# A change to a kernel

A Trainium2 kernel in raw Bass. Each change is traced through the code before it is run; then its result is given, and at the end why.

## The inputs

From the reference program:

~~~python
D_MODEL = 1024
BATCH = 1
SEQ = 256
DEPTH = 1
CHUNK = 64
RNN_WIDTH = 1024
RNN_BLOCKS = 16
RNN_BLOCK_DIM = RNN_WIDTH // RNN_BLOCKS
CONV_WIDTH = 4
LRU_C = 8.0
FOX_HEADS = 16
FOX_HEAD_DIM = 64
FOX_WIDTH = FOX_HEADS * FOX_HEAD_DIM
QUERY_BLOCK = 128
N_BRANCHES = 2
IN_COLS = 2 * RNN_WIDTH + 3 * FOX_WIDTH + FOX_HEADS + N_BRANCHES * D_MODEL
N_EXPERTS = 32
TOP_K = 4
D_FF = 1024
SWIGLU_LIMIT = 7.0
SWIGLU_ALPHA = 1.702
RMS_EPS = 1e-6
kernel_name = "hybrid_rglru_fox_moe_block"
_drawn_inputs = setup_inputs
def setup_inputs(seed: int = 0) -> dict:
    key = jax.random.key(seed)
    ks = jax.random.split(key, 24)
    f32 = jnp.float32
    nrm = lambda k, shape, scale: jax.random.normal(k, shape, f32) * scale
    u = jax.random.uniform(ks[9], (RNN_WIDTH,), f32, 0.9, 0.999)
    sig_l = u ** (1.0 / LRU_C)
    lru_lambda = jnp.log(sig_l) - jnp.log1p(-sig_l)
    return {
        "x": nrm(ks[0], (BATCH, SEQ, D_MODEL), 1.0),
        "g_mix": 1.0 + nrm(ks[1], (D_MODEL,), 0.02),
        "w_in": nrm(ks[2], (D_MODEL, IN_COLS), D_MODEL ** -0.5),
        "conv_w": nrm(ks[3], (CONV_WIDTH, RNN_WIDTH), CONV_WIDTH ** -0.5),
        "conv_b": nrm(ks[4], (RNN_WIDTH,), 0.01),
        "w_rg": nrm(ks[5], (RNN_BLOCKS, RNN_BLOCK_DIM, RNN_BLOCK_DIM), RNN_BLOCK_DIM ** -0.5),
        "b_rg": nrm(ks[6], (RNN_WIDTH,), 0.01),
        "w_ig": nrm(ks[7], (RNN_BLOCKS, RNN_BLOCK_DIM, RNN_BLOCK_DIM), RNN_BLOCK_DIM ** -0.5),
        "b_ig": nrm(ks[8], (RNN_WIDTH,), 0.01),
        "lru_lambda": lru_lambda,
        "b_f": 2.0 + nrm(ks[10], (FOX_HEADS,), 0.1),
        "w_lru_out": nrm(ks[11], (RNN_WIDTH, D_MODEL), RNN_WIDTH ** -0.5),
        "w_fox_out": nrm(ks[12], (FOX_WIDTH, D_MODEL), FOX_WIDTH ** -0.5),
        "w_o": nrm(ks[13], (D_MODEL, D_MODEL), D_MODEL ** -0.5),
        "g_ffn": 1.0 + nrm(ks[14], (D_MODEL,), 0.02),
        "w_router": nrm(ks[15], (D_MODEL, N_EXPERTS), D_MODEL ** -0.5),
        "b_router": nrm(ks[16], (N_EXPERTS,), 0.01),
        "w_gate_up": nrm(ks[17], (N_EXPERTS, D_MODEL, 2 * D_FF), D_MODEL ** -0.5),
        "b_gate_up": nrm(ks[18], (N_EXPERTS, 2 * D_FF), 0.01),
        "w_down": nrm(ks[19], (N_EXPERTS, D_FF, D_MODEL), D_FF ** -0.5),
        "b_down": nrm(ks[20], (N_EXPERTS, D_MODEL), 0.01),
        "g_final": 1.0 + nrm(ks[21], (D_MODEL,), 0.02),
    }
def setup_inputs(seed=0):
    import zlib
    import numpy as np
    out = dict(_drawn_inputs(seed))
    spreads = {}
    factors = {'b_rg': 26.616, 'b_ig': 25.74, 'b_gate_up': 8.0, 'b_down': 8.0, 'g_final': 20.972}
    for name, (base, spread) in spreads.items():
        noise = np.random.default_rng([zlib.crc32(name.encode()), seed]).standard_normal(out[name].shape)
        drawn = base * np.exp(spread * noise) if base else spread * noise
        out[name] = __import__('jax').numpy.asarray(drawn.astype(out[name].dtype))
    for name, factor in factors.items():
        out[name] = (out[name] * factor).astype(out[name].dtype)
    return out
~~~

## The kernel

This version passes the check below. Parts that the changes do not touch are left out, as marked.

~~~python
import math
from contextlib import ExitStack
import numpy as np
import concourse.bass as bass
from concourse import mybir
F32 = mybir.dt.float32
F32R = mybir.dt.float32r
I32 = mybir.dt.int32
ALU = mybir.AluOpType
ACT = mybir.ActivationFunctionType
AX = mybir.AxisListType
P = 128
S, D = 256, 1024
TT = S // P
KT = D // P
HEADS, HD = 16, 64
F_REST, F_ROWS = 96, 112
N_EXP, TOP_K, FF = 32, 4, 1024
CONV = 4
RMS_EPS = 1e-6
LRU_C = 8.0
LIMIT, ALPHA = 7.0, 1.702
MASKED = -1e30
BIG = 3.0e38
CC = 256
CHUNK = 2048
MIX_RING = 8
SLOTS = 64
ROUNDS = S // SLOTS
PAIRS = N_EXP // 2
GU_CHUNKS, DN_CHUNKS = KT, KT // 2
EXP_CHUNKS = GU_CHUNKS + DN_CHUNKS
ALL_CHUNKS = N_EXP * EXP_CHUNKS
C_LRU, C_K, C_Q, C_V, C_LG, C_GL, C_GF, C_WL, C_WF, C_WO = (4 * i for i in range(10))
MIX_CHUNKS = 40
W_IN_COL = {C_LRU: 0, C_K: 3072, C_Q: 2048, C_V: 4096, C_LG: 1024, C_GL: 5136, C_GF: 6160}
F_COL = 5120
assert MIX_CHUNKS % MIX_RING == 0
def together(e0):
    return [(e, c) for lo, hi in ((0, GU_CHUNKS), (GU_CHUNKS, EXP_CHUNKS)) for e in (e0, e0 + 1) for c in range(lo, hi)]
ORDER = together(0) + [(e, c) for e in range(2, N_EXP - 2) for c in range(EXP_CHUNKS)] + together(N_EXP - 2)
PLACE = {ec: q for q, ec in enumerate(ORDER)}
SCRATCH = 1024
N_PLACES = 23
PAIR_AT = [1, 3, 5, 7, 9, 21, 19, 11, 13, 15, 17]
SINGLES = 12
QUAD_AT = [7, 19, 11, 15, 1]
FIRST = [0] + [p + i for p in PAIR_AT for i in range(2)]
QUAD_FROM, QUAD_TO = EXP_CHUNKS * 8, EXP_CHUNKS * (N_EXP - 4)
def plan():
    loads = [(h, 1, FIRST[h % N_PLACES]) for h in range(N_PLACES + 1 + SINGLES)]
    for turn, h in enumerate(range(N_PLACES + 1 + SINGLES, QUAD_FROM, 2)):
        loads.append((h, 2, PAIR_AT[(turn + SINGLES // 2) % len(PAIR_AT)]))
    for turn, h in enumerate(range(QUAD_FROM, ALL_CHUNKS, 4)):
        p = QUAD_AT[turn % len(QUAD_AT)]
        loads += [(h, 4, p)] if h < QUAD_TO else [(h, 2, p), (h + 2, 2, p + 2)]
    h, _, p = loads.pop()
    return loads + [(h, 1, p), (h + 1, 1, p + 1)]
LOADS = plan()
BY_HALVES = range(N_PLACES - 4, N_PLACES)
AFTER, COUNT, LOAD_OF, PLACE_OF, TOTAL = [], [], {}, {}, [0] * N_PLACES
_last = {}
for _i, (_h, _n, _p) in enumerate(LOADS):
    AFTER.append(max((_last.get(_p + _m, -1) for _m in range(_n))))
    TOTAL[_p] += 2 if _i in BY_HALVES else 1
    COUNT.append(TOTAL[_p])
    for _m in range(_n):
        _last[_p + _m] = _h + _m
        LOAD_OF[_h + _m], PLACE_OF[_h + _m] = _i, _p + _m
EARLY = {20: 0, 24: 1, 32: 2, 36: 3}
NVEC = 72
V_GMIX, V_CONVW, V_CONVB, V_BRG, V_BIG, V_LAM, V_GFFN = 0, 8, 40, 48, 56, 64, 72
def hybrid_block(nc, x, g_mix, w_in, conv_w, conv_b, w_rg, b_rg, w_ig, b_ig, lru_lambda, b_f,
                 w_lru_out, w_fox_out, w_o, g_ffn, w_router, b_router, w_gate_up, b_gate_up,
                 w_down, b_down, g_final, out):
    ctx = ExitStack()
    with ctx:
        def sb(name, shape, dt=F32):
            return ctx.enter_context(nc.sbuf_tensor(name, shape, dt))
        def bank(name):
            return ctx.enter_context(nc.psum_tensor(name, [P, 512], F32))
        def sem(name):
            return ctx.enter_context(nc.semaphore(name))
        def alias(name, shape, dt, at):
            return nc.alloc_sbuf_tensor_at(name, shape, dt, offset=at)
        BUF = 4 * CHUNK
        PADDED = 4 * KT * (S + CONV - 1)
# ... lines 88 to 90 left out
        def take(n=BUF):
            at = where[0]
            where[0] += n
            return at
        def room(name, n):
            sb(name, [P, n // 4])
            return nc.sbuf_base - n
# ... lines 98 to 112 left out
        XC = alias("XC", [P, KT, S], F32, xc_at)
        r_at, i_at = at["r"], at["i"]
        R = alias("R", [P, KT, S], F32, r_at)
        I = alias("I", [P, KT, S], F32, i_at)
        y_hi = alias("y_hi", [P, KT, S], F32R, r_at)
        y_lo = alias("y_lo", [P, KT, S], F32R, i_at)
        LG = alias("LG", [P, KT, S], F32, lg_at)
        Q = alias("Q", [P, KT, S], F32, q_at)
        K = alias("K", [P, KT, S], F32, k_at)
        V = alias("V", [P, TT, D], F32, v_at)
        gl_at = take()
        GL = alias("GL", [P, KT, S], F32, gl_at)
        GF = alias("GF", [P, KT, S], F32, lp_at)
        probs_at = room("probs", 2 * 4 * 2 * 3 * P)
        L = alias("L", [P, 2, 3 * P], F32, probs_at)
        PT = alias("PT", [P, 2, 3 * P], F32, probs_at + 4 * 2 * 3 * P)
# ... lines 129 to 149 left out
        def flat(t):
            return t[:, :, :].rearrange("p a b -> p (a b)")
# ... lines 152 to 165 left out
        def as_read(t):
            return t.rearrange("q t (m i n) -> q t m i n", m=2, i=4)
# ... lines 168 to 170 left out
        slot = [alias(f"slot{i}", [P, CHUNK], F32, p) for i, p in enumerate(place_at)]
# ... lines 172 to 176 left out
        def strips(c):
            return as_read(x2)[:, :, c // 2, :, c % 2 * 64:c % 2 * 64 + 64]
        def h2T_at(k):
            return x_sb[:, k % 2, k // 2 * S:(k // 2 + 1) * S] if k < KT - 2 else h2T_tail[:, k % 2, :]
# ... lines 181 to 191 left out
        actT = gate.rearrange("p (j h s) -> p j h s", h=2, s=SLOTS)
        actT_late = alias("actT_late", [P, 512], F32, bias_at)[:, :].rearrange("p (j h s) -> p j h s", h=2, s=SLOTS)
        Y = flat(x_sb)[:, 1536:2048]
# ... lines 195 to 201 left out
        EW = N_EXP + TOP_K
# ... lines 203 to 211 left out
        acc_pair = [ctx.enter_context(nc.psum_tensor(n, [P, 1024], F32)) for n in ("s", "pt")]
        ps, (pt, po) = ([both[:, 0:512], both[:, 512:1024]] for both in acc_pair)
        ga, gb = bank("ga"), bank("gb")
# ... lines 215 to 221 left out
        loaded = [sem(f"slot{i}_loaded") for i in range(N_PLACES)]
# ... lines 223 to 229 left out
        chunk_done = sem("chunk_done")
# ... lines 231 to 247 left out
                             "pt_ready", "o_psum", "o_evac"))
        sumsq2, sumsq2_ready, rms2, bgu_part_ready, bgu_split, rest_row_ready, h2T_psum, h2T_ready, router_psum, neg_top, exp_top, mask_ready, pos_psum = (
            sem(n) for n in ("sumsq2", "sumsq2_ready", "rms2", "bgu_part_ready", "bgu_split", "rest_row_ready", "h2T_psum", "h2T_ready", "router_psum", "neg_top",
                             "exp_top", "mask_ready", "pos_psum"))
        comb_ready, maxp_ready, maxT_psum, flag_ready = (
            sem(n) for n in ("comb_ready", "maxp_ready", "maxT_psum", "flag_ready"))
        sel_first, gathered_early, first_by_act, first_by_dve = sem("sel_first"), sem("gathered_early"), sem("first_by_act"), sem("first_by_dve")
        sel_ready, selw_ready, onehot_ready, gathered, hga_ready, hgb_ready, gate_ready, up_ready, sig_ready, glu_ready, act_ready = (
            sem(n) for n in ("sel_ready", "selw_ready", "onehot_ready", "gathered", "hga_ready", "hgb_ready", "gate_ready",
                             "up_ready", "sig_ready", "glu_ready", "act_ready"))
        selw_transposed, selwt_ready, act_transposed, actT_ready, y_ready, scattered = (
            sem(n) for n in ("selw_transposed", "selwt_ready", "act_transposed", "actT_ready", "y_ready",
                             "scattered"))
        moe_round = sem("moe_round")
        bdn_split, table_sets, h2T_last, marked = sem("bdn_split"), sem("table_sets"), sem("h2T_last"), sem("marked")
        sumsq3, rms3, final_ready, out_stored = (sem(n) for n in ("sumsq3", "rms3", "final_ready", "out_stored"))
        block = ctx.enter_context(nc.Block())
        def mixer_chunk_src(c):
            g = c // 4 * 4
            if g == C_V:
                pair, half = divmod(c - g, 2)
                col = W_IN_COL[g] + pair * 2 * CC
                return w_in[half * D // 2:(half + 1) * D // 2, col:col + 2 * CC].rearrange("(k p) n -> p k n", p=P)
            if g in W_IN_COL:
                w, col = w_in, W_IN_COL[g] + (c - g) * CC
            else:
                w, col = {C_WL: w_lru_out, C_WF: w_fox_out, C_WO: w_o}[g], (c - g) * CC
            return w[:, col:col + CC].rearrange("(k p) n -> p k n", p=P)
        @block.sync
        def _(sp):
            for t in range(TT):
                sp.dma_start(x_sb[:, t, :], x[0, t * P:(t + 1) * P, :]).then_inc(x_loaded[t], 16)
            def load_src(e, c, n):
                if c < GU_CHUNKS:
                    rows, i0 = w_gate_up[bass.ds(e, 1), c // 4 * 4 * P:(c // 4 + 1) * 4 * P, :], c % 4
                else:
                    j, i0 = divmod(c - GU_CHUNKS, 2)
                    rows = w_down[bass.ds(e, 1), 4 * j * P:4 * (j + 1) * P, :]
                return rows.rearrange("e (p i) n -> p (e i n)", i=4)[:, i0 * CHUNK:(i0 + n) * CHUNK]
            def mix_split(c):
                sp.wait_ge(lo_front_ready, c + 1)
                sp.wait_ge(lo_back_ready, c + 1)
            free_after = {mix_at[i]: (lambda c=MIX_CHUNKS - MIX_RING + i: mix_split(c)) for i in range(MIX_RING)}
            free_after[at["spare"]] = free_after[at["spare2"]] = lambda: None
            free_after[lg_at] = lambda: sp.wait_ge(ylru_ready, 1)
            free_after[k_at] = lambda: sp.wait_ge(s_psum, HEADS)
            free_after[v_at] = lambda: sp.wait_ge(o_psum, HEADS)
            free_after[q_at] = lambda: (sp.wait_ge(o_hi_ready, 2), sp.wait_ge(o_lo_ready, 2))
            free_after[hl_at] = lambda: sp.wait_ge(chunk_done, C_WF + 4)
            free_after[lp_at] = lambda: sp.wait_ge(merged_ready, 5)
            free_after[xc_at] = lambda: (sp.wait_ge(m_hi_ready, 5), sp.wait_ge(m_lo_ready, 5))
            free_after[whi_at[0]] = free_after[wlo_at[0]] = lambda: sp.wait_ge(chunk_done, MIX_CHUNKS - 1)
            def load_expert(load):
                h, n, p = LOADS[load]
                e, c = ORDER[h]
                if AFTER[load] < 0:
                    free_after[place_at[p]]()
                else:
                    sp.wait_ge(chunk_done, MIX_CHUNKS + AFTER[load] + 1)
                to = {1: slot, 2: pairs, 4: quads}[n][p]
                if n < 4 or c < GU_CHUNKS:
                    sp.dma_start(to[:, :], load_src(e, c, n)).then_inc(loaded[p], 16)
                else:
                    sp.dma_start(to[:, :].rearrange("p (m x) -> p m x", m=2),
                                 w_down[bass.ds(e, 1), :, :].rearrange("e (m p i) n -> p (e m) (i n)", m=2, p=P)).then_inc(loaded[p], 16)
            for c in range(MIX_CHUNKS):
                if c == 4:
# ... lines 315 to 332 left out
                        for h in range(2):
                            sp.dma_start(bd[HD * h:HD * h + HD, :, HD * h:HD * h + HD], heads[h]).then_inc(gatew_loaded, 16)
            load_expert(len(EARLY))
            for i in range(4):
                sp.dma_start(bgu_raw[i * N_EXP:(i + 1) * N_EXP, :].rearrange("e (q n) -> e q n", q=2),
                             b_gate_up.rearrange("e (q h n) -> h e q n", q=2, h=2)[i // 2]).then_inc(late_loaded, 16)
            for i in range(4):
                sp.dma_start(bdn_raw[i * N_EXP:(i + 1) * N_EXP, :], b_down[:, i // 2 * 512:(i // 2 + 1) * 512]).then_inc(late_loaded, 16)
            for load in range(len(EARLY) + 1, BY_HALVES[0]):
                load_expert(load)
            for part in range(2):
                if part == 0:
                    sp.wait_ge(half_chunk, 3)
                else:
                    sp.wait_ge(chunk_done, MIX_CHUNKS)
                for load in BY_HALVES:
                    h, _, p = LOADS[load]
                    cols = slice(part * CHUNK // 2, (part + 1) * CHUNK // 2)
                    sp.dma_start(slot[p][:, cols], load_src(*ORDER[h], 1)[:, cols]).then_inc(loaded[p], 16)
            for load in range(N_PLACES, len(LOADS)):
                load_expert(load)
            sp.wait_ge(chunk_done, MIX_CHUNKS + N_PLACES + 1)
            sp.dma_start(gfin_b, g_final.rearrange("(a n) -> a n", a=1).broadcast_to([P, D])).then_inc(gfin_loaded, 16)
            sp.wait_ge(flag_ready, 1)
            over = sp.value_load(flag_i[0:1, 0:1], min_val=0, max_val=1)
            with sp.If(over > 0):
                sp.wait_ge(chunk_done, MIX_CHUNKS + ALL_CHUNKS)
                with sp.Fori(1, ROUNDS) as r:
                    with sp.Fori(0, N_EXP) as e:
                        for c in range(EXP_CHUNKS):
                            sp.wait_ge(chunk_done, r * ALL_CHUNKS + e * EXP_CHUNKS + (MIX_CHUNKS + c - EXP_CHUNKS + 1))
                            sp.dma_start(slot[spill + c][:, :], load_src(e, c, 1)).then_inc(loaded[spill + c], 16)
            sp.end_ifs()
            for t in range(TT):
                for h in range(2):
                    sp.wait_ge(final_ready, 2 * t + h + 1)
                    sp.dma_start(out[0, t * P:(t + 1) * P, h * 512:(h + 1) * 512],
                                 yo[:, t, h * 512:(h + 1) * 512]).then_inc(out_stored, 16)
            sp.wait_ge(out_stored, 16 * TT * 2)
        @block.gpsimd
        def _(g):
            steps = [0]
            def link(ins):
                steps[0] += 1
                ins.then_inc(gp_step, 1)
                g.wait_ge(gp_step, steps[0])
# ... lines 379 to 418 left out
        def _(act):
            steps = [0]
            def link(ins):
                steps[0] += 1
                ins.then_inc(act_step, 1)
                act.wait_ge(act_step, steps[0])
# ... lines 425 to 435 left out
            def evac(c):
                g, j = c // 4 * 4, c % 4
                act.wait_ge(chunk_done, c + 1)
                src = pj[c % 2][:, :].rearrange("p (a s) -> p a s", a=2)
                if g == C_V:
# ... lines 441 to 449 left out
            def split(c):
                act.wait_ge(mix_loaded[c % MIX_RING], 16 * (c // MIX_RING + 1))
                if c >= 2:
                    act.wait_ge(chunk_done, c - 1)
                act.activation(w_hi[c % 2][:, :, :], mix[c % MIX_RING].rearrange("p (k n) -> p k n", k=KT),
                               ACT.Identity).then_inc(hi_ready, 1)
            def after_chunk(c):
                if c + 2 < MIX_CHUNKS:
                    split(c + 2)
                if c < C_WL:
                    evac(c)
            def first_tap(c):
                act.wait_ge(pad_ready, 1)
                act.wait_ge(act_evac, c + 1)
                for j in (2 * c, 2 * c + 1):
                    act.activation(XC[:, j, :], lru_pad[:, j, 0:S], ACT.Identity, scale=vec[:, V_CONVW + j:V_CONVW + j + 1],
                                   bias=vec[:, V_CONVB + j:V_CONVB + j + 1]).then_inc(tap_ready, 1)
# ... lines 467 to 475 left out
            split(2)
            act.wait_ge(chunk_done, 1)
            act.activation(lru_pad[:, 0, CONV - 1:], pj[0][:, 0:S], ACT.Identity)
            act.activation(lru_pad[:, 1, CONV - 1:], gb[:, 0:S], ACT.Identity).then_inc(act_evac, 1)
            act.wait_ge(hT_lo_ready, 4)
            for j in range(KT):
# ... lines 482 to 547 left out
            for j in range(3):
                after_chunk(C_WF + j)
                act.wait_ge(chunk_done, C_WF + j + 1)
                act.wait_ge(merged_ready, j + 1)
                act.activation(y_hi[:, 2 * j:2 * j + 2, :], mg[:, 2 * j:2 * j + 2, :], ACT.Identity).then_inc(m_hi_ready, 1)
# ... lines 553 to 597 left out
            def hg_copy(p):
                act.wait_ge(gathered, p * 2 + 1)
                for k in range(KT // 2):
                    ins = act.activation(hg[:, k, :, :], ga[:, k * P:(k + 1) * P].rearrange("p (i s) -> p i s", i=2), ACT.Identity,
                                         scale=gain[:, k // 4, k % 4:k % 4 + 1])
                ins.then_inc(hga_ready, 1)
            def sigmoid_of(n):
                act.wait_ge(gate_ready, n + 1)
                act.activation(sig, gate, ACT.Sigmoid, scale=ALPHA).then_inc(sig_ready, 1)
            def actT_copy(n, to=actT, src=pj[0]):
                act.wait_ge(act_transposed, n + 1)
                act.activation(to, src[:, :].rearrange("p (j h s) -> p j h s", h=2, s=SLOTS), ACT.Identity).then_inc(actT_ready, 1)
            def selWT_copy(p, src=pj[1]):
                act.wait_ge(selw_transposed, p + 1)
                act.activation(selWT, src[:, :].rearrange("p (i n) -> p i n", i=2), ACT.Identity).then_inc(selwt_ready, 1)
            def Y_copy(n, chunks=None):
                act.wait_ge(chunk_done, n * EXP_CHUNKS + (MIX_CHUNKS + EXP_CHUNKS) if chunks is None else chunks)
                act.activation(Y, gb[:, :], ACT.Identity).then_inc(y_ready, 1)
            def first_copy(j, ready):
                for k in (2 * j, 2 * j + 1):
                    ins = act.activation(hg[:, k, :, :], quarter_bank[j][:, k % 2 * P:(k % 2 + 1) * P].rearrange("p (i s) -> p i s", i=2),
                                         ACT.Identity, scale=gain[:, k // 4, k % 4:k % 4 + 1])
                    ins.then_inc(ready, 1)
# ... lines 621 to 647 left out
            actT_copy(N_EXP - 1)
            act.wait_ge(chunk_done, MIX_CHUNKS + ALL_CHUNKS - DN_CHUNKS)
            act.activation(Y, gb[:, :], ACT.Identity).then_inc(y_ready, 1)
            act.wait_ge(flag_ready, 1)
            over = act.value_load(flag_i[0:1, 0:1], min_val=0, max_val=1)
# ... lines 653 to 666 left out
            act.end_ifs()
            act.activation(stat[:, 60:61], epsc[:, 0:1], ACT.Sqrt).then_inc(rms3, 1)
            act.wait_ge(gfin_loaded, 16)
            for t in range(TT):
                act.wait_ge(scattered, TT * N_EXP - 1 + t)
                act.activation(junk[t], acc_pair[t][:, :], ACT.Square, accum_out=stat[:, 62 + t:63 + t]).then_inc(sumsq3, 1)
                act.wait_ge(sumsq3, t + 1)
                act.activation(stat[:, 64 + t:65 + t], stat[:, 62 + t:63 + t], ACT.Sqrt, scale=1.0 / D,
                               bias=epsc[:, 0:1]).then_inc(rms3, 1)
        @block.vector
        def _(dve):
            v = nc.vector
            steps = [0]
            def link(ins):
                steps[0] += 1
                ins.then_inc(dve_step, 1)
                dve.wait_ge(dve_step, steps[0])
# ... lines 684 to 694 left out
            for t in range(TT):
                v.tensor_scalar(xs[:, t, :], x_sb[:, t, :], stat[:, 4 + t:5 + t], None, ALU.mult).then_inc(xs_ready, 1)
            v.memset(lru_pad[:, :, 0:CONV - 1], 0.0).then_inc(pad_ready, 1)
            dve.wait_ge(vec_psum, 1)
# ... lines 699 to 701 left out
            def split_lower(c):
                dve.wait_ge(hi_ready, c + 1)
                src = mix[c % MIX_RING].rearrange("p (k n) -> p k n", k=KT)
                for half, ready in ((slice(0, KT // 2), lo_front_ready), (slice(KT // 2, KT), lo_back_ready)):
                    v.tensor_tensor(w_lo[c % 2][:, half, :], src[:, half, :], w_hi[c % 2][:, half, :].bitcast(F32),
                                    ALU.subtract).then_inc(ready, 1)
# ... lines 708 to 733 left out
            def half_log1p_start(e, y, w, q):
                link(v.tensor_scalar(w, e, 2.0, None, ALU.add))
                link(v.reciprocal(w, w))
                link(v.tensor_tensor(y, e, w, ALU.mult))
                link(v.tensor_tensor(w, y, y, ALU.mult))
                link(v.tensor_scalar(q, w, 1.0 / 15.0, None, ALU.mult))
            def half_log1p_end(y, w, q):
                for k in (13, 11, 9, 7, 5, 3):
                    link(v.scalar_tensor_tensor(q, q, 1.0 / k, w, ALU.add, ALU.mult))
                link(v.scalar_tensor_tensor(q, q, 1.0, y, ALU.add, ALU.mult))
            def decay(j):
                dve.wait_ge(ri_ready, 2 * j + 1)
                v.tensor_scalar(R[:, j, :], R[:, j, :], lam[:, 0, j:j + 1], None, ALU.mult).then_inc(loga_ready, 1)
# ... lines 747 to 791 left out
            def merge_lru(c):
                dve.wait_ge(gl_ready, 1)
                dve.wait_ge(chunk_done, C_WL + c + 1)
                v.tensor_tensor(mg[:, 2 * c:2 * c + 2, :], pj[c % 2][:, :].rearrange("p (a s) -> p a s", a=2),
                                GL[:, 2 * c:2 * c + 2, :], ALU.mult).then_inc(dve_evac, 1)
# ... lines 797 to 882 left out
            def build_onehot(p):
                v.tensor_tensor(onehot[:, :, :], pick[:, bass.ds(p * 2, 2)].unsqueeze(2).broadcast_to([P, 2, P]),
                                same_half[:, :].unsqueeze(1).broadcast_to([P, 2, P]), ALU.mult).then_inc(onehot_ready, 1)
# ... lines 886 to 894 left out
            def add_last(t):
                v.tensor_tensor(strips(3)[:, t, :, :].rearrange("q i n -> q n i"),
                                x_sb[:, t, 3 * CC:].rearrange("q (n i) -> q n i", i=4),
                                pj[1 - t][:, t * CC:(t + 1) * CC].rearrange("q (n i) -> q n i", i=4), ALU.add).then_inc(x2_last, 1)
            def copy_h2T(t):
                dve.wait_ge(h2T_psum, 4 + 2 * t)
                cols = slice(t * P, (t + 1) * P)
                v.tensor_copy(h2T_tail[:, :, cols], acc[1][1][:, :].rearrange("p (a b) -> p a b", a=2)[:, :, cols]).then_inc(h2T_last, 1)
            def sum_squares(t):
                dve.wait_ge(sumsq2, TT * 3 + t + 1)
                v.tensor_reduce(stat[:, 20 + t:21 + t], stat[:, 48 + 4 * t:52 + 4 * t], AX.X, ALU.add).then_inc(sumsq2_ready, 1)
            def rms_inverse(t):
                dve.wait_ge(rms2, t + 1)
                link(v.reciprocal(stat[:, 26 + t:27 + t], stat[:, 22 + t:23 + t]))
            def logits(t):
                dve.wait_ge(router_psum, t + 1)
                link(v.scalar_tensor_tensor(lg[:, t, TOP_K:], (ga, gb)[t][:, 0:N_EXP], stat[:, 26 + t:27 + t],
                                            brt[:, :], ALU.mult, ALU.add))
                link(v.max(top8[:, t, :], lg[:, t, :]))
            def mask(t):
                link(v.match_replace(rep[:, t, :], top8[:, t, :], lg[:, t, :], -BIG))
                v.tensor_tensor(msk[:, t, :], rep[:, t, TOP_K:], lg[:, t, TOP_K:], ALU.not_equal).then_inc(mask_ready, 1)
            def negate_top(t):
                v.tensor_scalar(stat[:, 30 + t:31 + t], top8[:, t, TOP_K:TOP_K + 1], -1.0, None, ALU.mult).then_inc(neg_top, 1)
            def positions(t):
                dve.wait_ge(mask_ready, t + 1)
                dve.wait_ge(pos_psum, t + 1)
                link(v.scalar_tensor_tensor(pos[:, t, :], pos_at[t], 1.0, msk[:, t, :], ALU.add, ALU.mult))
# ... lines 923 to 938 left out
            def combine_weights():
                dve.wait_ge(exp_top, TT)
                link(v.tensor_tensor(expw[:, :, :], expw[:, :, :], msk[:, :, :], ALU.mult))
                link(v.reduce_sum(stat[:, 32:34], expw[:, :, :], AX.X))
                link(v.reciprocal(stat[:, 34:36], stat[:, 32:34]))
                v.tensor_tensor(comb, expw[:, :, :], stat[:, 34:36].unsqueeze(2).broadcast_to([P, TT, N_EXP]), ALU.mult).then_inc(comb_ready, 1)
                dve.wait_ge(comb_ready, 1)
            def find_overflow():
                dve.wait_ge(maxT_psum, 1)
                link(v.reduce_max(flag[0:1, 0:1], po[0:1, 0:P], AX.X))
                link(v.tensor_scalar(flag[0:1, 1:2], flag[0:1, 0:1], float(SLOTS) + 0.5, None, ALU.is_gt))
                v.tensor_copy(flag_i[0:1, 0:1], flag[0:1, 1:2]).then_inc(flag_ready, 1)
            def select(p, t):
                for i in range(2):
                    e = 2 * p + i
                    ins = v.tensor_scalar(sel[:, t, i, :], iota[:, 0, :], pos[:, t, e:e + 1], stat[:, 26 + t:27 + t], ALU.is_equal,
                                          ALU.mult)
                return ins
            def build_sel(p):
                select(p, 0)
                select(p, 1).then_inc(sel_ready, 1)
            def weigh_sel(p):
                for t in range(TT):
                    for i in range(2):
                        e = 2 * p + i
                        ins = v.tensor_scalar(selW[:, t, i, :].rearrange("p (u s) -> p u s", u=2), iota[:, :, :], pos[:, t, e:e + 1],
                                              comb[:, t, e:e + 1], ALU.is_equal, ALU.mult)
                ins.then_inc(selw_ready, 1)
            def build_sel_at(p, marks):
                v.tensor_tensor(sel, iota[:, :, :].unsqueeze(1).broadcast_to([P, TT, 2, SLOTS]),
                                pos[:, :, bass.ds(p * 2, 2)].unsqueeze(3).broadcast_to([P, TT, 2, SLOTS]),
                                ALU.is_equal).then_inc(marked, 1)
                dve.wait_ge(marked, marks + 1)
                v.tensor_tensor(sel.rearrange("p t i s -> p t (i s)"), sel.rearrange("p t i s -> p t (i s)"),
                                stat[:, 26:28].unsqueeze(2).broadcast_to([P, TT, P]), ALU.mult).then_inc(sel_ready, 1)
            def weigh_sel_at(p, marks):
                wide = [P, 2, 2, SLOTS]
                halves = [selW[:, t, :, :].rearrange("p i (u s) -> p i u s", u=2) for t in range(TT)]
                for t in range(TT):
                    v.tensor_tensor(halves[t], iota[:, :, :].unsqueeze(1).broadcast_to(wide),
                                    pos[:, t, bass.ds(p * 2, 2)].unsqueeze(2).unsqueeze(3).broadcast_to(wide),
                                    ALU.is_equal).then_inc(marked, 1)
                dve.wait_ge(marked, marks + 3)
                for t in range(TT):
                    ins = v.tensor_tensor(halves[t], halves[t],
                                          comb[:, t, bass.ds(p * 2, 2)].unsqueeze(2).unsqueeze(3).broadcast_to(wide), ALU.mult)
                ins.then_inc(selw_ready, 1)
            def hg_copy(p):
                dve.wait_ge(gathered, p * 2 + 2)
                v.tensor_tensor(hg[:, KT // 2:, :, :].rearrange("p i e s -> p i (e s)"),
                                gb[:, :].rearrange("p (i n) -> p i n", i=4),
                                gain[:, 1, :].unsqueeze(2).broadcast_to([P, KT // 2, P]), ALU.mult).then_inc(hgb_ready, 1)
            def glu_of(n, chunks=None):
                dve.wait_ge(chunk_done, n * EXP_CHUNKS + (MIX_CHUNKS + GU_CHUNKS) if chunks is None else chunks)
                v.tensor_scalar(gate, pj[0][:, :], LIMIT, None, ALU.min).then_inc(gate_ready, 1)
                v.tensor_scalar(up, pj[1][:, :], LIMIT, -LIMIT, ALU.min, ALU.max).then_inc(up_ready, 1)
                dve.wait_ge(gate_ready, n + 1)
                dve.wait_ge(sig_ready, n + 1)
                v.tensor_tensor(gate, gate, sig, ALU.mult).then_inc(glu_ready, 1)
                dve.wait_ge(up_ready, n + 1)
                dve.wait_ge(glu_ready, n + 1)
                v.scalar_tensor_tensor(up, up, 1.0, gate, ALU.add, ALU.mult).then_inc(act_ready, 1)
# ... lines 1001 to 1008 left out
            def first_copy(j, ready):
                v.tensor_tensor(hg[:, 2 * j:2 * j + 2, :, :].rearrange("p k i s -> p k (i s)"),
                                quarter_bank[j][:, 0:2 * P].rearrange("p (k n) -> p k n", k=2),
                                gain[:, j // 2, j % 2 * 2:j % 2 * 2 + 2].unsqueeze(2).broadcast_to([P, 2, P]), ALU.mult).then_inc(ready, 1)
# ... lines 1013 to 1019 left out
            for n in range(N_EXP):
# ... lines 1021 to 1024 left out
                if n % 2 and p < PAIRS:
# ... lines 1026 to 1029 left out
                    weigh_sel(p)
                    dve.wait_ge(chunk_done, n * EXP_CHUNKS + (MIX_CHUNKS + GU_CHUNKS + 1))
                    build_onehot(p)
                if n == N_EXP - 1:
                    dve.wait_ge(chunk_done, MIX_CHUNKS + ALL_CHUNKS)
                    v.tensor_copy(Y_last, ga[:, :]).then_inc(y_ready, 1)
                    dve.wait_ge(flag_ready, 1)
                    over = dve.value_load(flag_i[0:1, 0:1], min_val=0, max_val=1)
            with dve.If(over > 0):
                with dve.Fori(1, ROUNDS) as r:
# ... lines 1040 to 1042 left out
                    with dve.Fori(0, PAIRS) as p:
                        pair, n = r * PAIRS + p, r * N_EXP + p * 2
                        dve.wait_ge(moe_round, r)
                        build_sel_at(p, pair * 3 - 3 * PAIRS)
                        dve.wait_ge(chunk_done, n * EXP_CHUNKS + MIX_CHUNKS)
                        build_onehot(p)
                        dve.wait_ge(selw_transposed, pair)
# ... lines 1050 to 1056 left out
            for t in range(TT):
                dve.wait_ge(rms3, t + 2)
                link(v.reciprocal(stat[:, 44 + t:45 + t], stat[:, 64 + t:65 + t]))
                for h in range(2):
                    v.scalar_tensor_tensor(yo[:, t, h * 512:(h + 1) * 512], acc[t][h][:, :], stat[:, 44 + t:45 + t],
                                           gfin_b[:, h * 512:(h + 1) * 512], ALU.mult, ALU.mult).then_inc(final_ready, 1)
        @block.tensor
        def _(pe):
            mm = nc.tensor.matmul
            pe.wait_ge(ident_ready, 1)
            def stay_awake(count, to=pj[1]):
                for _ in range(count):
                    mm(to[:, 0:P], ident[:, :], ident[:, :], start=True, stop=True)
            stay_awake(18)
            pe.wait_ge(rows_loaded, 112)
            for i in range(4):
                nc.tensor.transpose(ga[:, NVEC + 2 * i:NVEC + 2 * i + 2], g2[:, :].rearrange("m (n i) -> m i n", i=4)[:, i, :], ident[0:2, 0:2])
            nc.tensor.transpose(ga[:, 0:NVEC], rows[0:NVEC, :], ident[0:NVEC, 0:NVEC]).then_inc(vec_psum, 1)
            for j in range(KT):
                for t in range(TT):
# ... lines 1077 to 1084 left out
            def free_pj(c):
                if c - 2 >= C_WL:
                    pe.wait_ge(dve_evac, c - 1 - C_WL)
                elif c >= 2:
                    pe.wait_ge(act_evac, {C_V + 1: C_V, C_V + 2: C_V, C_V + 3: C_V, C_V + 4: C_V + 2}.get(c, c - 1))
            def v_chunk(c):
# ... lines 1091 to 1099 left out
                for t in range(TT):
                    for m in range(KT // 2):
# ... lines 1102 to 1104 left out
                        for n, (w, x_) in enumerate(((w_hi, hT_hi), (w_hi, hT_lo), (w_lo, hT_hi))):
                            last = mm(v_banks[pair][t][:, :], x_[:, k, t * P:(t + 1) * P],
                                      w[b][:, 2 * m:2 * m + 2, :].rearrange("p a n -> p (a n)"),
                                      start=(k == 0 and n == 0), stop=(k == KT - 1 and n == 2))
                last.then_inc(chunk_done, 1)
            def chunk(c):
                g = c // 4 * 4
# ... lines 1112 to 1119 left out
                for a, k in order:
# ... lines 1121 to 1135 left out
                    if c == C_WF + 3 and (a, k) == (0, KT - 1):
                        last.then_inc(half_chunk, 1)
                last.then_inc(chunk_done, 1)
            def first_chunk():
                pe.wait_ge(hi_ready, 1)
                for n, (w, x_) in enumerate(((w_hi, hT_hi), (w_lo, hT_hi), (w_hi, hT_lo))):
                    for a in range(2):
                        for k in range(KT):
# ... lines 1144 to 1151 left out
                            last = mm((pj[0], gb)[a][:, 0:S], w[0][:, k, a * P:(a + 1) * P], x_[:, k, :],
                                      start=(n == 0 and k == 0), stop=(n == 2 and k == KT - 1))
                last.then_inc(chunk_done, 1)
            first_chunk()
            for c in range(1, C_K):
# ... lines 1157 to 1164 left out
            def sum_f_parts():
                pe.wait_ge(f_parts_ready, 1)
                pe.wait_ge(pick_ready, 1)
                for r0 in range(0, P, 2 * HEADS):
                    last = mm(po[r0:r0 + 2 * HEADS, 0:S], pick[:, 0:2 * HEADS], f_parts, start=True, stop=True)
                last.then_inc(f_psum, 1)
# ... lines 1171 to 1232 left out
            def x2_transpose(c, tiles=range(TT)):
                pe.wait_ge(dve_evac, C_WO - C_WL + c // 2 + 2)
                if c >= 2:
                    pe.wait_ge(x2_last, tiles[0] + 1)
                for j in range(2):
                    for t in tiles:
                        last = nc.tensor.transpose(acc[c // 2][c % 2][:, j * S + t * P:j * S + (t + 1) * P],
                                                   x2[:, t, (2 * c + j) * P:(2 * c + j + 1) * P], ident[:, :])
                last.then_inc(h2T_psum, 1)
            def route(c, t):
                for k in (2 * c, 2 * c + 1):
                    last = mm((ga, gb)[t][:, 0:N_EXP], h2T_at(k)[:, t * P:(t + 1) * P], wr[:, k, :], start=(k == 0),
                              stop=(k == KT - 1))
                return last
            def last_chunk():
                b = (MIX_CHUNKS - 1) % 2
                pe.wait_ge(lo_front_ready, MIX_CHUNKS)
                free_pj(MIX_CHUNKS - 1)
                for t in range(TT):
                    for k in range(KT):
                        if t == 0 and k == KT // 2:
                            pe.wait_ge(lo_back_ready, MIX_CHUNKS)
                        if t == 0 and k == KT - 2:
                            pe.wait_ge(h2T_ready, 2)
# ... lines 1257 to 1269 left out
                        if k == (KT - 1, KT // 2 - 1)[t]:
                            last.then_inc(half_chunk, 1)
                last.then_inc(chunk_done, 1)
            for c in range(3):
                chunk(C_WO + c)
# ... lines 1275 to 1298 left out
            def transpose_max():
                pe.wait_ge(maxp_ready, 1)
                nc.tensor.transpose(po[0:1, 0:P], stat[:, 36:37], ident[:, :]).then_inc(maxT_psum, 1)
            def add_residual(t, h):
                mm(acc[t][h][:, :], ident[:, :], as_read(x2)[:, t, h, :, :].rearrange("q i n -> q n i"), start=False, stop=True,
                   skip_group_check=True)
            def gather_half(b):
                for k in range(b * KT // 2, (b + 1) * KT // 2):
                    for t in range(TT):
                        last = mm((ga, gb)[b][:, k % 4 * P:(k % 4 + 1) * P], x2[:, t, k * P:(k + 1) * P], sel[:, t, :, :],
                                  start=(t == 0), stop=(t == TT - 1))
                last.then_inc(gathered, 1)
            def gate_up_bias(i, start=True):
                for b in range(2):
                    mm(pj[b][:, :], onehot[:, i, :], bgu[:, b * 512:(b + 1) * 512], start=start, stop=False, skip_group_check=not start)
            def gate_up(i, chunk_at, pair=None, between=None):
                if pair != 0:
                    gate_up_bias(i)
                for c in range(GU_CHUNKS):
                    w = chunk_at(c)
                    if between:
                        between(c)
                    if pair == 0 and c == 3:
                        gather_quarter(2)
                        gather_quarter(3)
                    if pair == 0 and c % 4 < 2:
                        pe.wait_ge(first_by_act, c // 2 + c % 2 + 1)
                    elif pair == 0 and c % 2 == 0:
                        pe.wait_ge(first_by_dve, c // 4 + 1)
                    if pair == 0 and c == 2:
                        pe.wait_ge(bgu_split, 1)
                        pe.wait_ge(onehot_ready, 1)
                        gate_up_bias(0, start=False)
                    if c == KT // 2 and pair:
                        pe.wait_ge(hgb_ready, pair)
                    for q in range(4):
                        h = SLOTS * (q % 2)
                        last = mm(pj[q // 2][h:h + SLOTS, :], hg[:, c, i, :], w[:, q * 512:(q + 1) * 512],
                                  start=(pair == 0 and c == 0), stop=(c == GU_CHUNKS - 1), skip_group_check=(pair == 0))
                    last.then_inc(chunk_done, 1)
            def transpose_selW(to=pj[1]):
                for i in range(2):
                    for t in range(TT):
                        last = nc.tensor.transpose(to[:, (i * TT + t) * P:(i * TT + t + 1) * P], selW[:, t, i, :], ident[:, :])
                last.then_inc(selw_transposed, 1)
            def transpose_act(to=pj[0]):
                for j in range(4):
                    last = nc.tensor.transpose(to[:, j * P:(j + 1) * P],
                                               up.rearrange("p (r i) -> p i r", i=4)[:, j, :], ident[:, :])
                last.then_inc(act_transposed, 1)
            def down_bias(i, to=gb):
                mm(to[:, :], onehot[:, i, :], bdn[:, :], start=True, stop=False)
            def down(i, chunk_at, actT=actT, to=gb, which=range(DN_CHUNKS)):
                for c in which:
                    w = chunk_at(GU_CHUNKS + c)
                    for a in range(2):
                        f = 2 * c + a
                        for q in range(2):
                            h = SLOTS * q
                            last = mm(to[h:h + SLOTS, :], actT[:, f % 4, f // 4, :],
                                      w[:, a * D + q * 512:a * D + (q + 1) * 512], start=False, stop=(f == KT - 1))
                    last.then_inc(chunk_done, 1)
            def scatter(i, t, first=False, Y=Y):
                for q in range(2):
                    h = SLOTS * q
                    last = mm(acc[t][q][:, :], selWT[h:h + SLOTS, i, t * P:(t + 1) * P], Y[h:h + SLOTS, :],
                              start=first, stop=True, skip_group_check=True)
                last.then_inc(scattered, 1)
            def gather_tile(j, t):
                for k in (2 * j, 2 * j + 1):
                    last = mm(quarter_bank[j][:, k % 2 * P:(k % 2 + 1) * P], x2[:, t, k * P:(k + 1) * P], sel[:, t, :, :],
                              start=(t == 0 and k % 2 == 0), stop=(t == TT - 1), skip_group_check=True)
                if t == TT - 1:
                    last.then_inc(gathered_early, 1)
            def gather_quarter(j):
                for k in (2 * j, 2 * j + 1):
                    for t in range(TT):
                        last = mm(quarter_bank[j][:, k % 2 * P:(k % 2 + 1) * P], x2[:, t, k * P:(k + 1) * P], sel[:, t, :, :],
                                  start=(t == 0), stop=(t == TT - 1))
                last.then_inc(gathered, 1)
            pe.wait_ge(sel_first, 1)
            gather_tile(0, 0)
            pe.wait_ge(sel_ready, 1)
            gather_tile(0, 1)
            for t in range(TT):
                gather_tile(1, t)
            def chunk_of(n, c):
                h = PLACE[n, c]
                load = LOAD_OF[h]
                if h == LOADS[load][0]:
                    pe.wait_ge(loaded[PLACE_OF[h]], 16 * COUNT[load])
                first, n_halves, p = LOADS[load]
                return {1: slot, 2: pairs, 4: quads}[n_halves][p][:, bass.ts(h - first, CHUNK)]
            def early_transposes(c):
                if c == 2:
                    pe.wait_ge(act_ready, 1)
                    transpose_act(pt)
                if c == 4:
                    pe.wait_ge(flag_ready, 1)
                    pe.wait_ge(selw_ready, 1)
                    transpose_selW(po)
            gate_up(0, lambda c: chunk_of(0, c), 0)
            pe.wait_ge(sel_ready, 2)
            gather_half(0)
            transpose_max()
            pe.wait_ge(gate_ready, 1)
            pe.wait_ge(up_ready, 1)
            gate_up(1, lambda c: chunk_of(1, c), between=early_transposes)
            pe.wait_ge(bdn_split, 1)
            pe.wait_ge(actT_ready, 1)
            down_bias(0)
            down(0, lambda c: chunk_of(0, c), actT_first)
# ... lines 1411 to 1415 left out
            for t in range(TT):
                scatter(0, t, True)
            pe.wait_ge(actT_ready, 2)
            pe.wait_ge(hgb_ready, 1)
            down_bias(1)
            down(1, lambda c: chunk_of(1, c))
            for n in range(2, N_EXP - 1):
                p, i = divmod(n, 2)
                def chunk_at(c):
                    return chunk_of(n, c)
                if i == 0:
# ... lines 1427 to 1443 left out
                pe.wait_ge(act_ready, n + 1)
                transpose_act()
                scatter(1 - i, 1)
                if n == N_EXP - 2:
                    break
                pe.wait_ge(actT_ready, n + 1)
                if i == 1 and p + 1 < PAIRS:
                    pe.wait_ge(hgb_ready, p + 1)
                down_bias(i)
                down(i, chunk_at)
                if 20 <= n < 20 + 2 * TT:
                    add_residual((n - 20) // 2, n % 2)
            pe.wait_ge(actT_ready, N_EXP - 1)
            pe.wait_ge(selwt_ready, PAIRS)
            gate_up(1, lambda c: chunk_of(N_EXP - 1, c))
            down_bias(0)
            down(0, lambda c: chunk_of(N_EXP - 2, c), actT_late, which=range(0, 2))
            pe.wait_ge(act_ready, N_EXP)
            transpose_act()
            down(0, lambda c: chunk_of(N_EXP - 2, c), actT_late, which=range(2, 4))
            down_bias(1, ga)
            pe.wait_ge(y_ready, N_EXP - 1)
            scatter(0, 0)
            pe.wait_ge(actT_ready, N_EXP)
            down(1, lambda c: chunk_of(N_EXP - 1, c), to=ga)
            scatter(0, 1)
            over = pe.value_load(flag_i[0:1, 0:1], min_val=0, max_val=1)
            pe.wait_ge(y_ready, N_EXP)
            for t in range(TT):
                scatter(1, t, Y=Y_last)
            with pe.If(over > 0):
                with pe.Fori(1, ROUNDS) as r:
                    with pe.Fori(0, PAIRS) as p:
                        pair = r * PAIRS + p
                        pe.wait_ge(sel_ready, pair + 1)
                        gather_half(0)
                        gather_half(1)
                        pe.wait_ge(hga_ready, pair)
                        pe.wait_ge(hgb_ready, pair)
                        pe.wait_ge(onehot_ready, pair + 1)
                        for i in range(2):
                            n = r * N_EXP + p * 2 + i
                            def chunk_at(c):
                                pe.wait_ge(loaded[spill + c], n * 16 + 16 * (TOTAL[spill + c] - N_EXP + 1))
                                return slot[spill + c][:, :]
                            gate_up(i, chunk_at)
# ... lines 1490 to 1493 left out
                            transpose_act()
                            pe.wait_ge(actT_ready, n + 1)
                            pe.wait_ge(selwt_ready, pair + 1)
                            down_bias(i)
# ... lines 1498 to 1502 left out
_INS = ["x", "g_mix", "w_in", "conv_w", "conv_b", "w_rg", "b_rg", "w_ig", "b_ig", "lru_lambda", "b_f", "w_lru_out",
        "w_fox_out", "w_o", "g_ffn", "w_router", "b_router", "w_gate_up", "b_gate_up", "w_down", "b_down", "g_final"]
def kernel(**inputs):
# ... lines 1506 to 1509 left out
    for name in _INS:
        a = np.ascontiguousarray(inputs[name])
        arrays[f"in_{name}"] = a
        args.append(nc.dram_tensor(f"in_{name}", a.shape, mybir.dt.from_np(a.dtype), kind="ExternalInput").ap())
    out = nc.dram_tensor("out_0", inputs["x"].shape, F32, kind="ExternalOutput").ap()
# ... lines 1515 to 1518 left out
~~~

## The check

Each version is built for the chip and then run in the instruction-level simulator with its race detector on. The run must end, and the outputs must be finite and agree with the reference within bounds. A version can fail by a data race, a semaphore race, a deadlock, NaN or inf, wrong values, a read of memory that it has not written, or a refusal by the build. The simulator fills memory that was never written with NaN and refuses most reads of bytes that still belong to an earlier tile.

## Change 1, to the kernel above

~~~diff
--- before.py
+++ after.py
@@ -53,11 +53,15 @@
         loads.append((h, 2, PAIR_AT[(turn + SINGLES // 2) % len(PAIR_AT)]))
     for turn, h in enumerate(range(QUAD_FROM, ALL_CHUNKS, 4)):
         p = QUAD_AT[turn % len(QUAD_AT)]
-        loads += [(h, 4, p)] if h < QUAD_TO else [(h, 2, p), (h + 2, 2, p + 2)]
-    h, _, p = loads.pop()
-    return loads + [(h, 1, p), (h + 1, 1, p + 1)]
+        if h < QUAD_TO:
+            loads.append((h, 4, p))
+        elif h < ALL_CHUNKS - 2 * DN_CHUNKS:
+            loads += [(h, 2, p), (h + 2, 2, p + 2)]
+        else:
+            loads += [(h + m, 1, p + m) for m in range(4)]
+    return loads
 LOADS = plan()
-BY_HALVES = range(N_PLACES - 4, N_PLACES)
+BY_HALVES = (*range(N_PLACES - 4, N_PLACES), len(LOADS) - 1)
 AFTER, COUNT, LOAD_OF, PLACE_OF, TOTAL = [], [], {}, {}, [0] * N_PLACES
 _last = {}
 for _i, (_h, _n, _p) in enumerate(LOADS):
@@ -345,12 +349,17 @@
                     sp.wait_ge(half_chunk, 3)
                 else:
                     sp.wait_ge(chunk_done, MIX_CHUNKS)
-                for load in BY_HALVES:
+                for load in BY_HALVES[:-1]:
                     h, _, p = LOADS[load]
                     cols = slice(part * CHUNK // 2, (part + 1) * CHUNK // 2)
                     sp.dma_start(slot[p][:, cols], load_src(*ORDER[h], 1)[:, cols]).then_inc(loaded[p], 16)
-            for load in range(N_PLACES, len(LOADS)):
+            for load in range(N_PLACES, BY_HALVES[-1]):
                 load_expert(load)
+            h, _, p = LOADS[BY_HALVES[-1]]
+            sp.wait_ge(chunk_done, MIX_CHUNKS + AFTER[BY_HALVES[-1]] + 1)
+            for part in range(2):
+                cols = slice(part * CHUNK // 2, (part + 1) * CHUNK // 2)
+                sp.dma_start(slot[p][:, cols], load_src(*ORDER[h], 1)[:, cols]).then_inc(loaded[p], 16)
             sp.wait_ge(chunk_done, MIX_CHUNKS + N_PLACES + 1)
             sp.dma_start(gfin_b, g_final.rearrange("(a n) -> a n", a=1).broadcast_to([P, D])).then_inc(gfin_loaded, 16)
             sp.wait_ge(flag_ready, 1)
@@ -1348,11 +1357,13 @@
                 last.then_inc(act_transposed, 1)
             def down_bias(i, to=gb):
                 mm(to[:, :], onehot[:, i, :], bdn[:, :], start=True, stop=False)
-            def down(i, chunk_at, actT=actT, to=gb, which=range(DN_CHUNKS)):
+            def down(i, chunk_at, actT=actT, to=gb, which=range(DN_CHUNKS), second_half=None):
                 for c in which:
                     w = chunk_at(GU_CHUNKS + c)
                     for a in range(2):
                         f = 2 * c + a
+                        if second_half and f == KT - 1:
+                            second_half()
                         for q in range(2):
                             h = SLOTS * q
                             last = mm(to[h:h + SLOTS, :], actT[:, f % 4, f // 4, :],
@@ -1386,7 +1397,7 @@
                 h = PLACE[n, c]
                 load = LOAD_OF[h]
                 if h == LOADS[load][0]:
-                    pe.wait_ge(loaded[PLACE_OF[h]], 16 * COUNT[load])
+                    pe.wait_ge(loaded[PLACE_OF[h]], 16 * (COUNT[load] - (load == BY_HALVES[-1])))
                 first, n_halves, p = LOADS[load]
                 return {1: slot, 2: pairs, 4: quads}[n_halves][p][:, bass.ts(h - first, CHUNK)]
             def early_transposes(c):
@@ -1456,16 +1467,19 @@
             pe.wait_ge(actT_ready, N_EXP - 1)
             pe.wait_ge(selwt_ready, PAIRS)
             gate_up(1, lambda c: chunk_of(N_EXP - 1, c))
+            def last_half():
+                pe.wait_ge(loaded[PLACE_OF[ALL_CHUNKS - 1]], 16 * COUNT[BY_HALVES[-1]])
             down_bias(0)
+            down_bias(1, ga)
             down(0, lambda c: chunk_of(N_EXP - 2, c), actT_late, which=range(0, 2))
             pe.wait_ge(act_ready, N_EXP)
             transpose_act()
             down(0, lambda c: chunk_of(N_EXP - 2, c), actT_late, which=range(2, 4))
-            down_bias(1, ga)
+            pe.wait_ge(actT_ready, N_EXP)
+            down(1, lambda c: chunk_of(N_EXP - 1, c), to=ga, which=range(0, 1))
             pe.wait_ge(y_ready, N_EXP - 1)
             scatter(0, 0)
-            pe.wait_ge(actT_ready, N_EXP)
-            down(1, lambda c: chunk_of(N_EXP - 1, c), to=ga)
+            down(1, lambda c: chunk_of(N_EXP - 1, c), to=ga, which=range(1, DN_CHUNKS), second_half=last_half)
             scatter(0, 1)
             over = pe.value_load(flag_i[0:1, 0:1], min_val=0, max_val=1)
             pe.wait_ge(y_ready, N_EXP)
~~~

### Trace

1. The diff in order, without judgement.
- `plan()`: the tail of the weight plan becomes pairs up to `ALL_CHUNKS - 2 * DN_CHUNKS`, then singles. It touches `LOADS`, `COUNT`, `TOTAL`, `AFTER` and `loaded[...]`.
- `BY_HALVES`: now a tuple with the index of the last load appended.
- Sync queue: the old halves loop uses `BY_HALVES[:-1]`. The main loop stops before the last load, which is issued as two DMAs, both incrementing `loaded[p]`.
- `down`: gains a `second_half` callback at `f == KT - 1`.
- `chunk_of`: the last load waits for one count less.
- PE tail: `down_bias(1, ga)` moves up. `down` of expert 31 is split around the `y_ready` wait and `scatter(0, 0)`. `last_half` waits for the full count.

2. The plan with numbers. `EXP_CHUNKS` is 12, `ALL_CHUNKS` 384, `QUAD_FROM` 96, `QUAD_TO` 336. The first quad turn is h=96 in place 7, as before. A middle turn, h=360, is turn 66, so p = `QUAD_AT[1]` = 19, giving (360,2,19) and (362,2,21). The threshold is 376. h=376 is turn 70, p=7: singles in 7..10. h=380 is turn 71, p=19: singles in 19..22. The last is (383,1,22), the same place the popped split gave before. All places are below 23.

3. Are the single sources right? `together(30)` puts gate/up of 30 and 31 at 360..375, down of 30 at 376..379, and down of 31 at 380..383. `load_src` for c=8..11 gives j,i0 = (0,0),(0,1),(1,0),(1,1), and slices `i0 * CHUNK:(i0 + 1) * CHUNK` of 4096 columns. Each single is 2048 columns, the size of a slot. In `chunk_of`, `h - first` is 0, so the slice is the whole slot.

4. Slot reuse. Place 22 was last filled by (362,2,21), holding 362 and 363, so `AFTER` of the last load is 363. The new `sp.wait_ge(chunk_done, MIX_CHUNKS + AFTER[BY_HALVES[-1]] + 1)` waits for 404, the increment after chunk 363 has been used. Places 19, 20 and 21 wait for 401, 402 and 403. Place 7 was last filled by (356,2,7), so its wait is 397. PE consumes in `ORDER`, so these values come before any need for the new chunks. No overwrite and no cycle here.

5. Tuple uses: `BY_HALVES[0]` is 19, so `range(len(EARLY) + 1, BY_HALVES[0])` is 5..18, and `BY_HALVES[:-1]` is 19..22. The main range runs from 23 to the last load exclusive. `TOTAL[_p] += 2` for the last load matches its two DMAs. The overflow wait, at n=32, is 32*16 + 16*(TOTAL-31) = 16*(TOTAL+1), so it follows the new totals.

6. The moved bias. `down_bias(1, ga)` starts a group in bank `ga` before `down(0, ...)`, which writes `gb`. Could ACT still be reading `ga`? Its last reader is `hg_copy(15)`, which ends in `hga_ready`; the lines where the pair's PE code waits for it are left out (1427 to 1443). In the old order, too, no `ga` wait stood between `gate_up(1, ...)` and the bias; the waits there are `act_ready` and, inside `down`, those on `loaded`, all of other buffers. Yet `act_ready` for expert 31 is fired by DVE after `sig_ready` 32, and ACT issues that sigmoid after the copy. In the new order the bias precedes that wait, but it follows `pe.wait_ge(actT_ready, N_EXP - 1)`, the ACT copy of expert 30's activations. That copy depends on expert 30's gate/up, whose `hg` operand is what `hg_copy(15)` writes. The read of `ga` has therefore ended before the bias. Its operands `onehot` and `bdn` are those the next bias used before.

7. Split `down` of expert 31. PE issues `transpose_act()`, finishes expert 30 (chunk_done 420), waits for `actT_ready` 32, runs c=0 into `ga` (421), then waits for `y_ready` 31. ACT does `actT_copy(N_EXP - 1)`, then waits for `MIX_CHUNKS + ALL_CHUNKS - DN_CHUNKS` = 420 and copies `gb` to `Y`. ACT never needs 421, and PE's waits are met in ACT's order, so there is no deadlock. ACT reads `gb` while PE writes `ga`: different banks. DVE reads `ga` after 424, the total.

8. Column halves. For c=3, a=0 is f=6 and reads `w[:, 0:1024]`; a=1 is f=7 and reads `w[:, 1024:2048]`. The callback precedes f=7. The DMA halves are columns 0:1024 and 1024:2048. The split fits the columns.

9. The counts on `loaded[22]`. The last load has `COUNT` = C, earlier fills of place 22 having brought the semaphore to 16*(C-2). The first wait is `16 * (COUNT[load] - (load == BY_HALVES[-1]))` = 16*(C-1), the second is 16*C. Between the two new `dma_start` lines stands no wait: the loop only computes `cols` and issues with `.then_inc(loaded[p], 16)`. Both are in flight together on one semaphore. Can the value 16*(C-1) be reached without the whole first half?

10. It can. The Trainium skill (DMA: Bandwidth & Descriptors) says that a DMA's 16 comes from SDMA engines that finish independently, and that with two DMAs in flight on one semaphore the wait for the first can pass on the second's early engine completions. Here both sides have 128 partitions outermost, so k is 16. One engine may post its +1 for both halves while another has posted none: the 16 units from 16*(C-2) to 16*(C-1) are then a mixture. PE would read `slot22[:, 0:1024]` for f=6 with some partitions unwritten. Same-queue issue gives no protection, since completion is not FIFO per issuing engine.

11. Does the earlier use of halves show the same wait? Loads 19..22 are issued in two parts too, but `COUNT` for them includes both and PE waits for the full count, which only both DMAs together can reach. No intermediate value is waited on there. Other loads on `loaded[p]` are separated by a `chunk_done` wait that follows consumption. The new intermediate wait is thus the first one on `loaded` that two outstanding DMAs can meet.

12. Weighing. The plan, slot reuse, banks, callback columns and PE/ACT order close. The open fault is the wait for 16*(C-1) on `loaded[22]`, which increments of either half can meet. It is a semaphore race by structure, and the unordered read of the first half follows from it. In simulated timing values might come out right, so the race detector is the expected first to object. The forecast is a semaphore race.

Verdict before the run: it fails with a semaphore race (chance of passing: 14 in 100).

### Result

The version failed with a semaphore race.

~~~text
SemaphoreRace: PE (I-7921) waits for semaphore $130 slot22_loaded >= 48, which can be met by SP (I-579) (incremented it to 48) and also by SP (I-580) (incremented it to 64): on hardware the wait may pass after either.
~~~

## Trying a fix

Steps 9 and 10 found this. C is 4, so PE's `slot22_loaded >= 48` is the first-half wait, while SP (I-579) and SP (I-580) are the two halves. The second half needs a separate count; `loaded[0]`, idle since load 23, supplies it without another semaphore.

~~~diff
--- before.py
+++ after.py
@@ -67,9 +67,10 @@
 for _i, (_h, _n, _p) in enumerate(LOADS):
     AFTER.append(max((_last.get(_p + _m, -1) for _m in range(_n))))
-    TOTAL[_p] += 2 if _i in BY_HALVES else 1
+    TOTAL[_p] += 2 if _i in BY_HALVES[:-1] else 1
     COUNT.append(TOTAL[_p])
     for _m in range(_n):
         _last[_p + _m] = _h + _m
         LOAD_OF[_h + _m], PLACE_OF[_h + _m] = _i, _p + _m
+TOTAL[0] += 1
 EARLY = {20: 0, 24: 1, 32: 2, 36: 3}
 NVEC = 72
@@ -360,5 +361,5 @@
             for part in range(2):
                 cols = slice(part * CHUNK // 2, (part + 1) * CHUNK // 2)
-                sp.dma_start(slot[p][:, cols], load_src(*ORDER[h], 1)[:, cols]).then_inc(loaded[p], 16)
+                sp.dma_start(slot[p][:, cols], load_src(*ORDER[h], 1)[:, cols]).then_inc(loaded[(p, 0)[part]], 16)
             sp.wait_ge(chunk_done, MIX_CHUNKS + N_PLACES + 1)
             sp.dma_start(gfin_b, g_final.rearrange("(a n) -> a n", a=1).broadcast_to([P, D])).then_inc(gfin_loaded, 16)
@@ -1398,5 +1399,5 @@
                 load = LOAD_OF[h]
                 if h == LOADS[load][0]:
-                    pe.wait_ge(loaded[PLACE_OF[h]], 16 * (COUNT[load] - (load == BY_HALVES[-1])))
+                    pe.wait_ge(loaded[PLACE_OF[h]], 16 * COUNT[load])
                 first, n_halves, p = LOADS[load]
                 return {1: slot, 2: pairs, 4: quads}[n_halves][p][:, bass.ts(h - first, CHUNK)]
@@ -1469,5 +1470,5 @@
             gate_up(1, lambda c: chunk_of(N_EXP - 1, c))
             def last_half():
-                pe.wait_ge(loaded[PLACE_OF[ALL_CHUNKS - 1]], 16 * COUNT[BY_HALVES[-1]])
+                pe.wait_ge(loaded[0], 16 * TOTAL[0])
             down_bias(0)
             down_bias(1, ga)
~~~

Place 22 now counts three DMAs, so its wait for 48 needs the whole first half. `loaded[0]` stands at 32 from chunks 0 and 23; the second half raises it to 48, after `chunk_done` 404 and hence after PE's earlier waits. Any overflow wait that reads these totals follows them. The remaining risk is a fault in the reordered PE tail, or in a left-out use of `loaded[0]`, that the first message hid; the tail's order looks sound. Chance of passing: 87 in 100.

The patched version passed the check.

The run confirms that the split counts close the race and that the reordered tail passes; it was not run on a chip. The patch cures the fault: 48 on place 22 and 48 on `loaded[0]` each need the whole of one half on top of the 32 from two earlier loads. It adds no wait and gives up nothing of the change. That `loaded[0]` was idle rests partly on left-out lines. `TOTAL[0] += 1` makes `last_half` wait for 48 and not for 32, which the second half needs in every case; the overflow waits read it only if `spill` is 0, a value set in left-out lines.

## Why change 1 failed

The Trainium skill's page "DMA: Bandwidth & Descriptors" gives the deciding rule: with two DMAs in flight on one semaphore, the wait for the first can pass on early completions of the second. A chip could be harmed too: by that page PE could read columns 0:1024 of slot 22 before they land. Before the change the last load was one DMA, and PE waited for the full count of loads 19 to 22.

The trace in hindsight. Steps 9 and 10 decided it, and both hold: no wait between the two `dma_start` lines, and an intermediate count awaited. Step 11 rightly separates the older halves, whose full count needs both DMAs. Step 6 rested partly on left-out lines for ACT's order and for the `hga_ready` wait; the patched version keeps `down_bias(1, ga)` early, so the check raised nothing there, which settles nothing about the chip.

To carry over. When one load is split into DMAs in flight together and the consumer waits for a part, give each awaited part its own semaphore; a shared one is sound only if the wait is for the full total.
